# A change to a kernel

A Trainium2 kernel in Tile. Each change is traced through the code before it is run; then its result is given, and at the end why.

## The inputs

From the reference program:

~~~python
D_MODEL = 2048
BATCH = 1
SEQ = 256
DEPTH = 2
N_MEM = 256
N_MIXERS = 2
N_DIFF_LAYERS = (DEPTH + 1) // 2
N_MLA_LAYERS = DEPTH // 2
ROPE_THETA = 500000.0
Q_BLOCK = 128
EPS = 1e-6
DA_HEAD_DIM = 128
DA_HEADS = D_MODEL // (2 * DA_HEAD_DIM)
DA_ROT = DA_HEAD_DIM // 4
MLA_NOPE = 128
MLA_ROPE = 64
MLA_V = 128
MLA_HEADS = D_MODEL // MLA_V
MLA_Q_LORA = D_MODEL // 4
MLA_KV_LORA = D_MODEL // 4
CA_HEADS = 4
CA_HEAD_DIM = 128
D_FF = 4 * D_MODEL
kernel_name = "hybrid_diffattn_mla_memxattn_sqrelu"
_drawn_inputs = setup_inputs
def setup_inputs(seed: int = 0) -> dict:
    key = jax.random.key(seed)
    ks = jax.random.split(key, 22)
    D = D_MODEL
    return {
        "x": _normal(ks[0], (BATCH, SEQ, D), 1.0),
        "mem": _normal(ks[1], (BATCH, N_MEM, D), 1.0),
        "positions": jnp.broadcast_to(jnp.arange(SEQ, dtype=jnp.int32), (BATCH, SEQ)),
        "attn_norm": _gain(ks[2], (DEPTH, D)),
        "cross_norm": _gain(ks[3], (DEPTH, D)),
        "mlp_norm": _gain(ks[4], (DEPTH, D)),
        "mem_norm": _gain(ks[5], (D,)),
        "final_norm": _gain(ks[6], (D,)),
        "da_wqkv": _normal(ks[7], (N_DIFF_LAYERS, D, 3 * D), D ** -0.5),
        "da_lambda": _normal(ks[8], (N_DIFF_LAYERS, 4, DA_HEAD_DIM), 0.1),
        "da_subln": _gain(ks[9], (N_DIFF_LAYERS, 2 * DA_HEAD_DIM)),
        "da_wo": _normal(ks[10], (N_DIFF_LAYERS, D, D), D ** -0.5),
        "mla_wdown": _normal(ks[11], (N_MLA_LAYERS, D, MLA_Q_LORA + MLA_KV_LORA + MLA_ROPE), D ** -0.5),
        "mla_q_norm": _gain(ks[12], (N_MLA_LAYERS, MLA_Q_LORA)),
        "mla_kv_norm": _gain(ks[13], (N_MLA_LAYERS, MLA_KV_LORA)),
        "mla_wuq": _normal(ks[14], (N_MLA_LAYERS, MLA_Q_LORA, MLA_HEADS * (MLA_NOPE + MLA_ROPE)), MLA_Q_LORA ** -0.5),
        "mla_wukv": _normal(ks[15], (N_MLA_LAYERS, MLA_KV_LORA, MLA_HEADS * (MLA_NOPE + MLA_V)), MLA_KV_LORA ** -0.5),
        "mla_wo": _normal(ks[16], (N_MLA_LAYERS, MLA_HEADS * MLA_V, D), (MLA_HEADS * MLA_V) ** -0.5),
        "ca_wq": _normal(ks[17], (DEPTH, D, CA_HEADS * CA_HEAD_DIM), D ** -0.5),
        "ca_wkv": _normal(ks[18], (DEPTH, D, 2 * CA_HEADS * CA_HEAD_DIM), D ** -0.5),
        "ca_wo": _normal(ks[19], (DEPTH, CA_HEADS * CA_HEAD_DIM, D), (CA_HEADS * CA_HEAD_DIM) ** -0.5),
        "mlp_wup": _normal(ks[20], (DEPTH, D, D_FF), D ** -0.5),
        "mlp_wdown": _normal(ks[21], (DEPTH, D_FF, D), D_FF ** -0.5),
    }
def setup_inputs(seed=0):
    import zlib
    import numpy as np
    out = dict(_drawn_inputs(seed))
    spreads = {}
    factors = {'cross_norm': 8.0,
     'mlp_norm': 2.703,
     'mem_norm': 8.0,
     'final_norm': 2.789,
     'da_subln': 3.83,
     'mla_q_norm': 8.0,
     'mla_kv_norm': 8.0}
    for name, (base, spread) in spreads.items():
        noise = np.random.default_rng([zlib.crc32(name.encode()), seed]).standard_normal(out[name].shape)
        drawn = base * np.exp(spread * noise) if base else spread * noise
        out[name] = __import__('jax').numpy.asarray(drawn.astype(out[name].dtype))
    for name, factor in factors.items():
        out[name] = (out[name] * factor).astype(out[name].dtype)
    return out
~~~

## The kernel

This version passes the check below. Parts that the changes do not touch are left out, as marked.

~~~python
import math
from contextlib import ExitStack
import numpy as np
import concourse.bass as bass
import concourse.tile as tile
from concourse import mybir
from concourse._compat import with_exitstack
F32 = mybir.dt.float32
F32R = mybir.dt.float32r
I32 = mybir.dt.int32
AF = mybir.ActivationFunctionType
ALU = mybir.AluOpType
AX = mybir.AxisListType
P = 128
D = 2048
S = 256
NT = 2
CH = 512
# ... lines 19 to 23 left out
EVS = 7
# ... lines 25 to 35 left out
def trunk(ctx, tc, x, xT, mem, memT, positions, gcols, gfinal, lam_vecs, consts, W, out):
    nc = tc.nc
    def pool(name, bufs, space=None):
        kw = {"space": space} if space else {}
        return ctx.enter_context(tc.tile_pool(name=name, bufs=bufs, **kw))
    keep = pool("keep", 1)
    wraw = pool("wraw", RAWS)
    whalf = pool("whalf", 4)
    units = pool("units", 12)
    work = pool("work", 2)
# ... lines 46 to 48 left out
    def nm(s):
        serial[0] += 1
        return f"{s}_{serial[0]}"
    def unit():
        return units.tile([P, 2, 4, S], F32R, tag="unit", name=nm("unit"))
    def bank(tag="ax"):
        return banks.tile([P, CH], F32, tag="bank", name=nm(tag))
# ... lines 56 to 77 left out
                self.waits = None
                self.ready = clock[0] + d
        def due(self):
            if self.waits is not None:
                if not self.waits.done:
                    return math.inf
                self.waits = None
                self.ready = clock[0]
            return self.ready
    def pump():
        while True:
            now = [t for t in side if t.due() <= clock[0]]
            if not now:
                return
            min(now, key=lambda t: (t.ready, t.serial)).step()
    def need(tasks):
        for task in tasks:
            while not task.done:
                nxt = min(side, key=lambda t: (t.due(), t.serial))
                clock[0] = max(clock[0], nxt.due())
                nxt.step()
    class Held:
        def __init__(self, tile):
            self.tile = tile
            self.tasks = []
        def run(self, gen):
            self.tasks.append(Task(gen))
            return self
        def get(self, half, kk, t):
            return self.tile[:, half, kk, t * P : (t + 1) * P]
        def __getitem__(self, i):
            return self.tile[i]
    def side_bank():
        while not free_banks[0]:
            yield 0.5
        free_banks[0] -= 1
        return bank()
    def give_back():
        free_banks[0] += 1
    def mmul(o, stationary, moving, start, stop, alone=True):
        n = 1
        for d in moving.shape[1:]:
            n *= d
        clock[0] += max(0.11, n / 2400 + 0.0133)
        return nc.tensor.matmul(o, stationary, moving, start=start, stop=stop, skip_group_check=not alone)
    def flip(o, src):
        clock[0] += 0.109
        nc.tensor.transpose(o, src, ident)
    def f32(ap):
        return ap.bitcast(F32)
    def load(dst, src, queue=None):
        tc.keep_in_program_order((queue or nc.sync).dma_start(dst, src))
# ... lines 130 to 135 stand in the diff
        raw = raw_tile()
        n = 4 * width
        m = n // loads
        for i in range(loads):
            load(raw[:, i * m : (i + 1) * m], src[:, i * m : (i + 1) * m], queue)
        return halves_of(raw, n, pieces)
    class split_pieces:
# ... lines 143 to 148 stand in the diff
            if at == 0:
# ... lines 150 to 156 stand in the diff
        split = split_pieces(raw, n, pieces)
        for _ in range(pieces):
            split.next()
        return split.halves
    plan = []
    ready = []
    begun = []
    AHEAD = 4
    def fill():
        while len(ready) < AHEAD and plan:
            job = plan.pop(0)
            if callable(job) and job not in begun:
                job.begin()
            if plan and callable(plan[0]):
                begun.append(plan[0])
                plan[0].begin()
            if callable(job):
                ready.append(job())
            else:
                name, i, width = job
                ready.append(split_weights(W[name][i, :, : 4 * width], width))
    taken = [0]
    hooks = {}
    def take():
        fill()
        got = ready.pop(0)
        fill()
        taken[0] += 1
        if taken[0] in hooks:
            for hook in hooks[taken[0]]:
                hook()
        return got
    def unit_part(o, a, h, hi, lo, t, first, last):
        width = o.shape[-1]
        for k in range(2):
            kk = 2 * h + k
            ah, al = a.get(0, kk, t), a.get(1, kk, t)
            wh = hi[:, k * width : (k + 1) * width]
            wl = lo[:, k * width : (k + 1) * width]
            mmul(o, ah, wh, first and kk == 0, False)
            mmul(o, ah, wl, False, False)
            mmul(o, al, wh, False, last and kk == 3)
        pump()
    def matmul_chunk(acts, width=CH, turns=False):
        ps = [bank("mm") for _ in range(NT)]
        n = len(acts)
        def part(u, h, hi, lo, t):
            unit_part(ps[t][:, :width], acts[u], h, hi, lo, t, u == 0, u == n - 1)
        def ready_unit(u):
            need(acts[u].tasks)
        for u in range(n - 2 if turns else n):
            for h, (hi, lo) in enumerate(take()):
                ready_unit(u)
                for t in range(NT):
                    part(u, h, hi, lo, t)
        if turns:
# ... lines 213 to 215 left out
            for t in range(NT):
                for p in parts:
                    part(*p, t)
        return ps
    def chunk_T(acts, dst):
        ps = [bank("mm") for _ in range(2)]
# ... lines 222 to 229 left out
                        at = slice(k * CH + i * P, k * CH + (i + 1) * P)
                        ah, al = acts[u][:, 0, kk, :], acts[u][:, 1, kk, :]
                        first = u == 0 and kk == 0 and i % 2 == 0
                        last = u == n - 1 and kk == 3 and i % 2 == 1
                        mmul(o, hi[:, at], ah, first, False, False)
                        mmul(o, hi[:, at], al, False, False, False)
                        mmul(o, lo[:, at], ah, False, last, False)
                pump()
        def task():
            for p in range(2):
                pair_T(dst, p, ps[p])
            yield T_TURN
        dst.run(task())
    def pair_T(dst, p, ps):
        hi = dst[:, 0, 2 * p : 2 * p + 2, :]
        src = ps.rearrange("p (h q) -> p h q", h=2)
        nc.scalar.copy(hi, src)
        nc.vector.tensor_tensor(dst[:, 1, 2 * p : 2 * p + 2, :], src, f32(hi), ALU.subtract)
    def mm3(o, sh, sl, mh, ml, start, stop):
        mmul(o, sh, mh, start, False)
        mmul(o, sh, ml, False, False)
        mmul(o, sl, mh, False, stop)
    const = work.tile([P, NC_], F32, tag="ev", name="const", padded_shape=[P, CH], bufs=EVS)
    g = keep.tile([P, NG], F32, name="g")
    pos = keep.tile([P, NT], I32, name="pos")
    lamv = work.tile([P, 4, P], F32, tag="ev", name="lamv", bufs=EVS)
    xs = [keep.tile([P, D], F32, name=f"x{t}") for t in range(NT)]
    identr = keep.tile([P, P], F32R, name="identr")
    ident = f32(identr)
    maskr = keep.tile([P, P], F32R, name="maskr")
    mhalf = keep.tile([P, 1], F32, name="mhalf")
    nc.vector.memset(mhalf, -0.5)
    def split(dst, t, src):
        n = src.shape[1]
        hi = dst[:, 0, :n, t * P : (t + 1) * P]
        nc.scalar.copy(hi, src)
        nc.vector.tensor_tensor(dst[:, 1, :n, t * P : (t + 1) * P], src, f32(hi), ALU.subtract)
    def scaled(src, cols):
        tmp = work.tile([P, 4, P], F32, tag="ev", name=nm("xg"), bufs=EVS)
        nc.vector.tensor_tensor(tmp, src, cols.unsqueeze(2).broadcast_to([P, 4, P]), ALU.mult)
        return tmp
    def transpose4(src, pt):
        for k in range(4):
            flip(pt[:, k * P : (k + 1) * P], src[:, k * P : (k + 1) * P])
        return pt.rearrange("p (k t) -> p k t", k=4)
    def given_unit(src, u, gcol, pieces=None):
        dst = Held(unit())
        rows = raw_tile().rearrange("p (k t) -> p k t", t=S)
        for k, n in ((0, 1), (1, 1), (2, 2)) if pieces else ((0, 2), (2, 2)):
            load(rows[:, k : k + n], src[:, 4 * u + k : 4 * u + k + n, :])
            if pieces and k == 0:
                load(g, gcols)
            for i in range(k, k + n):
# ... lines 283 to 293 stand in the diff
        nc.vector.tensor_scalar(r[:, :n], ss, 1.0 / count, EPS, ALU.mult, ALU.add)
        nc.gpsimd.tensor_tensor(r[:, :n], r[:, :n], mhalf.broadcast_to([P, n]), ALU.pow)
        return r
    def row_norm(ss, count):
        tot = small.tile([P, 1], F32, tag="tot", name=nm("tot"))
        nc.vector.tensor_reduce(tot, ss, AX.X, ALU.add)
        return rsqrt_mean(tot, 1, count)
    def times(r, c, keep_name):
        o = small.tile([P, 1], F32, tag="times", name=nm(keep_name))
        nc.vector.tensor_scalar(o, r, c, None, ALU.mult)
        return o
    class Stream:
        def __init__(self, gcol):
            self.gcol = gcol
            self.units = {}
            self.ss = [small.tile([P, 4], F32, tag="ss", name=nm("ss"), bufs=6) for _ in range(NT)]
        def feed(self, c, t, ps):
            if c not in self.units:
                self.units[c] = Held(unit())
            xc = xs[t][:, c * CH : (c + 1) * CH]
            def task():
                sum_squares(self.ss[t][:, c : c + 1], xc)
                yield T_ADD
                pt = transpose4(xc, ps)
                split(self.units[c], t, scaled(pt, g[:, self.gcol + 4 * c : self.gcol + 4 * c + 4]))
                yield T_TURN
            self.units[c].run(task())
        def done(self):
            self.rstd = [row_norm(self.ss[t], D)[:, 0:1] for t in range(NT)]
            return [self.units[c] for c in range(4)]
    class Forms(Stream):
        def __init__(self, gcol):
            super().__init__(gcol)
            self.raw = [raw_tile().rearrange("p (k t) -> p k t", t=P) for _ in range(NT)]
            self.forms = {}
        def form(self, key):
            if key not in self.forms:
                self.forms[key] = Held(unit().rearrange("p a k (h t) -> p a (k h) t", t=P))
            return self.forms[key]
        def pieces(self, key):
            f = self.form(key)
            return f.tasks, lambda half, kk: f[:, half, kk]
        def halves(self, key, x, src):
            f = self.form(key)
            hi = f[:, 0, 4 * x : 4 * x + 4]
            nc.scalar.copy(hi, src)
            nc.vector.tensor_tensor(f[:, 1, 4 * x : 4 * x + 4], src, f32(hi), ALU.subtract)
        def feed(self, c, t, ps):
            xc = xs[t][:, c * CH : (c + 1) * CH]
            def task():
                sum_squares(self.ss[t][:, c : c + 1], xc)
                yield T_ADD
                pt = transpose4(xc, ps)
                rows = self.raw[t][:, 4 * c : 4 * c + 4]
                cols = g[:, self.gcol + 4 * c : self.gcol + 4 * c + 4]
                nc.vector.tensor_tensor(rows, pt, cols.unsqueeze(2).broadcast_to([P, 4, P]), ALU.mult)
# ... lines 350 to 352 left out
        def sums(self):
# ... lines 354 to 356 left out
            for x in range(2):
                views = [self.raw[t][:, 8 * h + 4 * x : 8 * h + 4 * x + 4] for t in range(NT) for h in range(2)]
# ... lines 359 to 361 left out
        def sums_of(self, x, a11, a12, a21, a22):
            for key, o, p, q, op in (
                ("s1", a22, a21, a22, ALU.subtract), ("s3", a21, a11, a21, ALU.subtract),
                ("s2", a22, a22, a11, ALU.subtract), ("s4", a12, a12, a22, ALU.add),
            ):
                nc.vector.tensor_tensor(o, p, q, op)
                self.halves(key, x, o)
                yield
        def done(self):
            self.rstd = [row_norm(self.ss[t], D)[:, 0:1] for t in range(NT)]
            keys = ("s1", "s2", "s3", "s4")
            task = Task(self.sums())
            for key in keys:
                self.form(key).tasks.append(task)
            return self
        def unit_of(self, u):
            return FormUnit(self, u)
    class GivenForms(Forms):
        def __init__(self, units):
            self.units = units
            self.forms = {}
            task = Task(self.sums())
            for key in ("s1", "s2", "s3", "s4"):
                self.form(key).tasks.append(task)
        def sums(self):
            for x in range(2):
                rows = f32(unit()).rearrange("p a k t -> p (a k) t")
                for h in range(2):
                    part = self.units[2 * h + x].tile
                    in_turn(nc.vector.tensor_tensor(rows[:, 4 * h : 4 * h + 4], f32(part[:, 0]), f32(part[:, 1]), ALU.add))
                    yield T_TURN
                views = [rows[:, 4 * h : 4 * h + 4, t * P : (t + 1) * P] for t in range(NT) for h in range(2)]
                for _ in self.sums_of(x, *views):
                    yield T_TURN
        def pieces(self, key):
            if key in self.forms:
                return super().pieces(key)
            t, h = key
            return [], lambda half, kk: self.units[2 * h + kk // 4].get(half, kk % 4, t)
    class FormUnit:
        def __init__(self, forms, u):
            self.tiles = [forms.form((t, u // 2)) for t in range(NT)]
            self.at = 4 * (u % 2)
            self.tasks = [k for f in self.tiles for k in f.tasks]
        def get(self, half, kk, t):
            return self.tiles[t][:, half, self.at + kk]
    def add_residual(t, c, ps):
        xc = xs[t][:, c * CH : (c + 1) * CH]
        nc.vector.tensor_tensor(xc, xc, ps, ALU.add)
    def evacuate(ps, scale):
        e = work.tile([P, CH], F32, tag="ev", name=nm("ev"), bufs=EVS)
        nc.scalar.activation(e[:, : ps.shape[1]], ps, AF.Copy, scale=scale)
        return e
    def rope(view, cos, sin, heads, half):
        a, b = view[:, :, 0:half], view[:, :, half : 2 * half]
# ... lines 417 to 430 stand in the diff
                yield 0.5
            e = evacuate(ps, scale() if given else scale)
            if rot:
                cos, sin, heads, half = rot
                rope(e.rearrange("p (h d) -> p h d", h=heads), cos, sin, heads, half)
            yield T_ROT + given_wait if rot else T_EV
            b = ps
            if spare:
                b = yield from side_bank()
            split(dst, t, transpose4(e, b))
            if spare:
                give_back()
            yield T_TURN
        dst.run(task())
    def values(ps, t, scale, dst):
        hi = dst[:, 0, 2 * t : 2 * t + 2, :].rearrange("p a b -> p (a b)")
        lo = dst[:, 1, 2 * t : 2 * t + 2, :].rearrange("p a b -> p (a b)")
        if scale is None:
            nc.scalar.copy(hi, ps)
            nc.vector.tensor_tensor(lo, ps, f32(hi), ALU.subtract)
            return
        nc.scalar.activation(hi, ps, AF.Copy, scale=scale)
        nc.vector.scalar_tensor_tensor(lo, ps, scale, f32(hi), ALU.mult, ALU.subtract)
    def val(v, half, kb, lo, n):
        return v[:, half, 2 * kb : 2 * kb + 2, :].rearrange("p a b -> p (a b)")[:, lo : lo + n]
    def softmax(sb, n, scale=None):
        w = CH // n
        nmax = small.tile([P, 4], F32, tag="nmax", name=nm("nmax"))
        ssum = small.tile([P, 4], F32, tag="ssum", name=nm("ssum"))
        pr = work.tile([P, CH], F32, tag="ev", name=nm("p"), bufs=EVS)
        nc.vector.tensor_reduce(nmax[:, :n], sb.rearrange("p (n k) -> p n k", n=n), AX.X, ALU.max, negate=True)
        if scale is not None:
            nc.vector.tensor_scalar(nmax[:, :n], nmax[:, :n], scale, None, ALU.mult)
        for i in range(n):
            nc.scalar.activation(
                pr[:, i * w : (i + 1) * w], sb[:, i * w : (i + 1) * w], AF.Exp,
                bias=nmax[:, i : i + 1], scale=1.0 if scale is None else scale, accum_out=ssum[:, i : i + 1],
            )
        rs = small.tile([P, 4], F32, tag="rsum", name=nm("rsum"))
        nc.vector.reciprocal(rs[:, :n], ssum[:, :n])
        return pr, rs
    def prob_T(src, n, pt):
        for i in range(n):
            flip(pt[:, i * P : (i + 1) * P], src[:, i * P : (i + 1) * P])
        o = raw_tile().bitcast(F32R)[:, : 2 * CH].rearrange("p (a c) -> p a c", a=2)
        nc.scalar.copy(o[:, 0, : n * P], pt[:, : n * P])
        nc.vector.tensor_tensor(o[:, 1, : n * P], pt[:, : n * P], f32(o[:, 0, : n * P]), ALU.subtract)
        return o
    def scores(sb, blocks, nk, t, causal):
        m = len(blocks)
        view = sb[:, : m * nk].rearrange("p (m k) -> p m k", m=m)
        masked = causal and nk == P
# ... lines 483 to 492 left out
    def attend4(score_pairs, inputs, v, dst, causal, row_scale=None):
        pTs = [raw_tile().bitcast(F32R).rearrange("p (a b c d) -> p a b c d", a=2, b=2, c=2) for _ in range(2)]
        def probs(t, heads, nk):
            sb = yield from side_bank()
            scores(sb, [score_pairs(h, nk) for h in heads], nk, t, False)
            if causal:
                view = sb[:, : len(heads) * nk].rearrange("p (m k) -> p m k", m=len(heads))[:, :, t * P :]
                nc.vector.tensor_tensor(view, view, f32(maskr).unsqueeze(1).broadcast_to([P, len(heads), P]), ALU.add)
            pr, rs = softmax(sb, len(heads), row_scale and row_scale[t])
            nc.vector.tensor_tensor(
                pr.rearrange("p (h k) -> p h k", k=nk), pr.rearrange("p (h k) -> p h k", k=nk),
                rs[:, : len(heads)].unsqueeze(2).broadcast_to([P, len(heads), nk]), ALU.mult,
# ... lines 505 to 508 left out
            for p in range(heads[0] // 2, heads[-1] // 2 + 1):
                at = (2 * p - heads[0]) * nb
                src = pt[:, at : at + 2 * nb].rearrange("p (h b) q -> p h b q", b=nb)
                hi = pTs[p][:, 0, :, :nb, t * P : (t + 1) * P]
                nc.scalar.copy(hi, src)
                nc.vector.tensor_tensor(pTs[p][:, 1, :, :nb, t * P : (t + 1) * P], src, f32(hi), ALU.subtract)
# ... lines 515 to 565 left out
    def attend_diff(q, k, v, dst, coef, subcols, slack):
        def block(t, heads, out):
            nk = (t + 1) * P
            sb = yield from side_bank()
            comps = [s for h in heads for s in (2 * h, 2 * h + 1)]
            scores(sb, [[(q, s, k[:, 0, s, :nk], k[:, 1, s, :nk])] for s in comps], nk, t, True)
            n = 2 * len(heads)
            pr, rs = softmax(sb, n)
            nc.vector.tensor_tensor(rs[:, :n], rs[:, :n], coef[:, :n], ALU.mult)
            a = work.tile([P, S], F32, tag="a", name=nm("a"))
            for i in range(len(heads)):
# ... lines 577 to 579 left out
                nc.vector.tensor_scalar(ai, p1, rs[:, 2 * i + 1 : 2 * i + 2], None, ALU.mult)
                nc.vector.scalar_tensor_tensor(ai, p0, rs[:, 2 * i : 2 * i + 1], ai, ALU.mult, ALU.add)
# ... lines 582 to 591 left out
            for i, h in enumerate(heads):
# ... lines 593 to 598 left out
        def normed(t, blocks, out):
# ... lines 600 to 602 left out
            ss = small.tile([P, 2], F32, tag="ss2", name=nm("ss2"))
# ... lines 604 to 606 left out
            os = work.tile([P, CH], F32, tag="ev", name=nm("os"), bufs=EVS)
            for h in range(2):
                nc.scalar.activation(os[:, h * S : (h + 1) * S], po[:, h * S : (h + 1) * S], AF.Copy, scale=r[:, h : h + 1])
            yield T_NORM + slack
            pt = transpose4(os, po)
            for i in range(4):
                hi = dst[:, 0, i, t * P : (t + 1) * P]
                nc.scalar.activation(hi, pt[:, i], AF.Copy, scale=subcols[:, i : i + 1])
                nc.vector.scalar_tensor_tensor(dst[:, 1, i, t * P : (t + 1) * P], pt[:, i], subcols[:, i : i + 1], f32(hi), ALU.mult, ALU.subtract)
# ... lines 616 to 640 left out
        plan.extend(j for line in mlp_lines[l] for item in line for j in item.jobs)
# ... lines 642 to 654 left out
    class Seven:
# ... lines 656 to 659 left out
        def __init__(self, name, chunk, b=None):
            self.name, self.chunk, self.b = name, chunk, b
            self.raw = {}
# ... lines 663 to 665 left out
        def fetch(self, i, j, x):
            raw = raw_tile()
            load(raw, self.source(i, j, x))
            return raw
        def begin(self, p, x):
            r, other = self.raw, None
# ... lines 672 to 678 left out
            if other is not None:
                in_turn(nc.vector.tensor_tensor(r[p, x], r[p, x], other, ALU.add))
        def added(self, o, block, x):
            tc.keep_in_program_order(nc.gpsimd.dma_start(o, self.source(*block, x), accum_op=ALU.add))
        def spent(self, p, x):
            if p in self.ADDED:
                after, block = self.ADDED[p]
                self.raw[after, x] = self.raw[p, x]
                self.added(self.raw[p, x], block, x)
        def job(self, p, x):
            def run():
                split = split_pieces(self.raw[p, x], 4 * CH, 2)
# ... lines 691 to 698 left out
        def products(self, a, u, copied, out):
            p, x = u
            tasks, form = a.pieces(self.A[p])
# ... lines 702 to 716 left out
            def add(o, p, q, op=ALU.add):
                nc.vector.tensor_tensor(o, p, q, op)
            def row(tag):
                return work.tile([P, CH], F32, tag="ev", name=nm(tag), bufs=EVS)
            c, b = copied, self.banks
            if p in ("p1", "p5"):
                c[p] = row(p)
                nc.scalar.copy(c[p], o)
            elif p == "p2":
                out(0, 0, o, row("r"))
            elif p == "p6":
                u2, c22 = c["p1"], c["p5"]
                u3, c12 = row("u3"), row("c12")
                add(u2, b["p6"], u2)
                add(c12, b["p3"], u2, ALU.subtract)
                out(0, 1, c12, c12)
                add(u3, b["p7"], u2)
                add(c22, c22, u3, ALU.subtract)
                out(1, 1, c22, c22)
                c["u3"] = u3
            elif p == "p4":
                u3 = c["u3"]
                add(u3, b["p4"], u3)
                out(1, 0, u3, u3)
    class Chained(Seven):
        def begin(self, p, x):
            r = self.raw
            if p in self.B:
                r[p, x] = self.fetch(*self.B[p], x)
            elif p == "p5":
                r[p, x], r["p7", x] = r["p1", x], self.fetch(0, 1, x)
                in_turn(nc.vector.tensor_tensor(r[p, x], r[p, x], r["p7", x], ALU.add))
        def spent(self, p, x):
            if p == "p5":
                self.added(self.raw["p7", x], (1, 1), x)
# ... lines 752 to 773 left out
        line, rest = first[:6], first[6:] + rest
        pairs = []
        held = None
# ... lines 777 to 783 left out
                    pairs.append(("p4", held))
            held = by["p4"]
        extra = len(rest) - len(pairs) - 5
        for n, (p, (x0, x1)) in enumerate(pairs):
            line.append(x0)
            if p == "p3" and extra > 0 and n > 6:
                line.append(rest.pop(0))
                extra -= 1
            line += [x1, rest.pop(0)]
        line += rest[:2] + held + rest[2:]
        return line, down(MLP_BLOCKS - 1)
    mlp_lines = {l: mlp_line(l) for l in range(2)}
    def diff_line(gi):
        values_of = lambda g: [("da_wqkv", 12 * g + 8 + u, CH) for u in range(4)]
        others = values_of(0) if gi == 0 else [("da_wo", 4 * c + gi - 1, CH) for c in range(4)]
        others = [Item(None, None, [job]) for job in others + values_of(gi + 1)]
        seven = Chained("da_wqkv", 3 * (gi + 1)).items()
        line, others = (others[:1], others[1:]) if gi else (others[:2], others[2:])
        for n in (1, 1, 1, 0, 1, 2, 1) if gi else (1, 1, 0, 0, 1, 2, 1):
            line += seven[:2] + others[:n]
            del seven[:2], others[:n]
        return line
    diff_lines = [diff_line(gi) for gi in range(3)]
    plan_k("da_wqkv", 8)
    for line in diff_lines:
        plan.extend(j for item in line for j in item.jobs)
    plan_rows("da_wo", 2)
    plan_k("ca_wkv0", 4)
    plan_rows("da_wo", 3)
    plan_cross(0)
    plan_mlp(0)
    plan_k("mla_wdown", 8, 3 * P)
    plan_k("mla_wdown_end", 4, 320)
    def plan_q(gi):
        plan.append(("mla_uq_rope", gi, 256))
        plan.append(("mla_uq", gi, CH))
    plan_q(0)
    for gi in range(4):
        if gi > 1:
            plan_rows("mla_wo", gi - 2)
        if gi == 0:
            plan_q(1)
        plan_k("mla_ukv", 2, start=2 * gi)
        if 0 < gi < 3:
            plan_q(gi + 1)
    plan_rows("mla_wo", 2)
    plan_k("ca_wkv1", 4)
    plan_rows("mla_wo", 3)
    plan_cross(1)
    plan_mlp(1)
    first = raw_tile()
    for i in range(4):
        load(first[:, i * CH : (i + 1) * CH], W["da_wqkv"][0][:, i * CH : (i + 1) * CH], nc.scalar)
# ... lines 837 to 843 stand in the diff
        nc.tensor.matmul(idle, blank[:, :P], blank, start=True, stop=True)
# ... lines 845 to 850 stand in the diff
        if 0 < u < 3:
            ready.append(split_weights(W["da_wqkv"][u], CH, loads=2))
            plan.pop(0)
    posf = keep.tile([P, NT], F32, name="posf")
    cos = keep.tile([P, NT, NF], F32, name="cos")
    sin = keep.tile([P, NT, NF], F32, name="sin")
    ang, turn = (
        work.tile([P, 4, 32], F32, tag=f"rope{i}", name=n, bufs=1)
        .rearrange("p a b -> p (a b)")[:, : NT * NF].rearrange("p (t f) -> p t f", t=NT)
        for i, n in enumerate(("ang", "turn"))
    )
    lp = work.tile([P, 2, P], F32, tag="a", name="lp")
    ls = keep.tile([P, 2], F32, name="ls")
    coef = keep.tile([P, 4], F32, name="coef")
    gsub = keep.tile([P, 4], F32, name="gsub")
    gq = keep.tile([P, 4], F32, name="gq")
    def x_pieces(at, n):
        for t, c in [(t, c) for t in range(NT) for c in range(4)][at : at + n]:
            xc = xs[t][:, c * CH : (c + 1) * CH]
            load(xc, x[t * P : (t + 1) * P, c * CH : (c + 1) * CH])
            sum_squares(norm.ss[t][:, c : c + 1], xc)
    def first_norm():
        x_pieces(6, 2)
        load(lamv, lam_vecs)
        norm.rstd = [row_norm(norm.ss[t], D)[:, 0:1] for t in range(NT)]
        da_scales.append(keep2(norm.rstd, SC_DA, "rq"))
        da_scales.append(keep2(norm.rstd, 1.0, "r1"))
        lambdas()
    def tables():
        nc.vector.tensor_copy(posf, pos)
        for t in range(NT):
            nc.vector.tensor_scalar(ang[:, t], const[:, C_FREQ : C_FREQ + NF], posf[:, t : t + 1], None, ALU.mult)
        MAGIC = 1.5 * 2.0**23
        PI_LE = 3.1415925
        nc.vector.tensor_scalar(turn, ang, 1.0 / (2.0 * math.pi), MAGIC, ALU.mult, ALU.add)
        nc.vector.tensor_scalar(turn, turn, MAGIC, None, ALU.subtract)
        for part in (6.28125, 0.0019350051879882812, 2.0 * math.pi - 6.28125 - 0.0019350051879882812):
            nc.vector.scalar_tensor_tensor(ang, turn, -part, ang, ALU.mult, ALU.add)
        nc.vector.tensor_scalar(ang, ang, PI_LE, -PI_LE, ALU.min, ALU.max)
        nc.scalar.activation(sin, ang, AF.Sin)
        nc.vector.tensor_scalar(turn, ang, math.pi / 2.0, -2.0 * math.pi, ALU.is_gt, ALU.mult)
        nc.vector.scalar_tensor_tensor(ang, ang, math.pi / 2.0, turn, ALU.add, ALU.add)
        nc.vector.tensor_scalar(ang, ang, PI_LE, -PI_LE, ALU.min, ALU.max)
        nc.scalar.activation(cos, ang, AF.Sin)
        nc.scalar.copy(identr, const[:, C_ID : C_ID + P])
        nc.scalar.copy(maskr, const[:, C_MASK : C_MASK + P])
    def lambdas():
        lv = lamv.rearrange("p (a b) d -> p a b d", b=2)
        nc.vector.tensor_tensor(lp, lv[:, :, 0, :], lv[:, :, 1, :], ALU.mult)
        nc.vector.tensor_reduce(ls, lp, AX.X, ALU.add)
        nc.scalar.activation(ls, ls, AF.Exp)
        nc.vector.memset(coef, 1.0)
        nc.vector.tensor_tensor(coef[:, 1:2], ls[:, 1:2], ls[:, 0:1], ALU.subtract)
        nc.vector.tensor_scalar(coef[:, 1:2], coef[:, 1:2], -LAMBDA_INIT, None, ALU.add)
        nc.vector.tensor_copy(coef[:, 3:4], coef[:, 1:2])
        for i in range(2):
            nc.vector.tensor_scalar(gq[:, 2 * i : 2 * i + 2], g[:, G_Q + 2 * i : G_Q + 2 * i + 2], SC_MLA, None, ALU.mult)
            nc.vector.tensor_scalar(gsub[:, 2 * i : 2 * i + 2], g[:, G_SUB : G_SUB + 2], 1.0 - LAMBDA_INIT, None, ALU.mult)
    mem_rstd = []
    def mem_norm():
        for t in range(NT):
            ss = small.tile([P, 4], F32, tag="ss", name=nm("ss"), bufs=6)
            rows = raw_tile()
# ... lines 914 to 917 left out
            k = keep.tile([P, 1], F32, name=nm("memr"))
            nc.vector.tensor_copy(k, r[:, 0:1])
            mem_rstd.append(k)
    def keep2(rs, scale, tag):
        o = []
        for t in range(NT):
            k = small.tile([P, 1], F32, tag=tag, name=nm(tag), bufs=4)
            nc.vector.tensor_scalar(k, rs[t], scale, None, ALU.mult)
            o.append(k)
        return o
    def mem_keys(m):
        mk = Held(unit())
        ps = matmul_chunk(m)
        for t in range(NT):
            heads_T(ps[t], t, mem_rstd[t], mk)
# ... lines 933 to 935 left out
        ps = matmul_chunk(m, turns=True)
# ... lines 937 to 960 left out
        held = ahead.pop(0) + project_kv(0)
# ... lines 962 to 988 left out
    def mlp(l, norm, gnext):
# ... lines 990 to 993 left out
        def out(b, c, t, src, r, wait):
# ... lines 995 to 997 left out
            def task():
                nc.scalar.activation(r, src, AF.Relu, scale=rstd[t])
# ... lines 1000 to 1006 left out
        def finish_chunk(of, ps, nxt):
            for t in range(NT):
                if of.kind == "up":
                    r = work.tile([P, CH], F32, tag="ev", name=nm("ev"), bufs=EVS)
# ... lines 1011 to 1019 left out
        def run(line, nxt=None):
# ... lines 1021 to 1045 left out
        line, end = mlp_lines[l]
# ... lines 1047 to 1057 left out
    da_scales = []
    made = []
    def tables_in():
        load(const, consts)
        load(pos, positions)
        x_pieces(0, 2)
    def forms_of_x():
        made.append(GivenForms(acts))
    hooks[1] = (tables_in,)
    hooks[2] = (lambda: x_pieces(2, 2), tables, forms_of_x,)
    hooks[3] = (lambda: x_pieces(4, 2),)
    hooks[4] = (first_norm,)
    hd = DA_ROT // 2
    def rotation(t):
        return cos[:, t, :hd], sin[:, t, :hd], 4, hd
    def chunk_steps(units_in, finish):
        n = len(units_in)
        ps = [bank("mm") for _ in range(NT)]
        for u, act in enumerate(units_in):
            need(act.tasks)
            for h, (hi, lo) in enumerate(take()):
                for t in range(NT):
                    unit_part(ps[t], act, h, hi, lo, t, u == 0, u == n - 1)
            if u == n - 1:
                finish(ps)
            yield
    def value_steps(dst):
        def finish(ps):
            v = unit()
            for t in range(NT):
                values(ps[t], t, da_scales[1][t], v)
            dst.append(v)
        yield from chunk_steps(acts, finish)
    def output_steps(o):
        for c in range(4):
            def finish(ps):
                for t in range(NT):
                    add_residual(t, c, ps[t])
            yield from chunk_steps([o], finish)
    def rotated_T(src, r, t, i, dst, free):
        nc.scalar.activation(r, src, AF.Copy, scale=da_scales[i][t])
        rope(r.rearrange("p (h d) -> p h d", h=4), *rotation(t))
        def task():
            yield T_ROT + 4.0
            while not free():
                yield 0.5
            b = yield from side_bank()
            split(dst, t, transpose4(r, b))
            give_back()
            yield T_TURN
        dst.run(task())
    def attend_group(q, k, v, slack):
        o = Held(unit())
        attend_diff(q, k, lambda: v[0] if v else None, o, coef, gsub, slack)
        return o
    q, k = Held(unit()), Held(unit())
# ... lines 1114 to 1120 stand in the diff
        o = attend_group(q, k, v, 5.0)
        nq, nk, nv = Held(unit()), Held(unit()), []
        other = value_steps(v) if gi == 0 else output_steps(before)
        other_then = value_steps(nv)
        def produced(t, c, src, r, o=o, pair=(nq, nk)):
            rotated_T(src, r, t, c, pair[c], lambda: all(task.done for task in o.tasks))
        for item in line:
            if item.of is not None:
                item.of.products(made[0], item.u, copied, produced)
            elif next(other, 0) == 0:
                next(other_then)
        next(other_then, 0)
        q, k, v, before = nq, nk, nv, o
    free_banks[0] += 1
    o = attend_group(q, k, v, 0.0)
    m = []
    def memory_unit(c):
        if c == 1:
            mem_norm()
        m.append(given_unit(memT, c, G_MEM))
    project_group(before, each=memory_unit)
    mk = mem_keys(m)
    norm = Stream(G_CROSS)
    project_group(o, norm)
    norm = cross(0, norm, m, mk)
    norm = mlp(0, norm, G_ATTN + 16)
# ... lines 1147 to 1152 stand in the diff
        for t in range(NT):
            nc.scalar.activation(es[t][:, at : at + n], ps[t][:, lo : lo + n], AF.Copy, scale=rk[t])
    def latent(es, gcols):
        dst = Held(unit())
        def task(t):
            yield T_LAT
            b = yield from side_bank()
            split(dst, t, scaled(transpose4(es[t], b), gcols))
            give_back()
            yield T_TURN
        for t in range(NT):
            ss = small.tile([P, 1], F32, tag="ssl", name=nm("ssl"))
            sum_squares(ss, es[t])
            r = rsqrt_mean(ss, 1, CH)
            nc.scalar.activation(es[t], es[t], AF.Copy, scale=r[:, 0:1])
            dst.run(task(t))
        return dst
    def latent_rows():
        return [work.tile([P, CH], F32, tag="ev", name=nm("lat"), bufs=EVS) for _ in range(NT)]
    eq, ekv = latent_rows(), latent_rows()
    ps = matmul_chunk(acts, LAT)
    latent_piece(eq, 0, ps, 0, LAT)
    ps = matmul_chunk(acts, LAT)
    latent_piece(eq, LAT, ps, 0, CH - LAT)
    latent_piece(ekv, 0, ps, CH - LAT, 2 * LAT - CH)
    cq = latent(eq, gq)
    ps = matmul_chunk(acts, 320)
# ... lines 1180 to 1186 stand in the diff
    ckv = latent(ekv, g[:, G_KV : G_KV + 4])
    def shared_key():
        for t in range(NT):
            e = ropes[t]
            rope(e[:, 0:1, 0:64], cos[:, t, hd:], sin[:, t, hd:], 1, hm)
            nc.vector.tensor_copy(e[:, 1, 64:128], e[:, 0, 0:64])
        yield T_ROT
        b = yield from side_bank()
        for t in range(NT):
            pt = b[:, 2 * t * P : 2 * (t + 1) * P]
            for i in range(2):
                flip(pt[:, i * P : (i + 1) * P], ropes[t][:, i, :])
        for t in range(NT):
            split(krope, t, b[:, 2 * t * P : 2 * (t + 1) * P].rearrange("p (k t) -> p k t", k=2))
        give_back()
        yield T_TURN
    def project_q(gi):
        qr, q = Held(unit()[:, :, :2]), Held(unit())
        ps = matmul_chunk([cq], 256)
        def rotated(ps):
            es = []
            for t in range(NT):
                e = evacuate(ps[t][:, :256], 1.0)
                rope(e[:, :256].rearrange("p (h d) -> p h d", h=4), cos[:, t, hd:], sin[:, t, hd:], 4, hm)
                es.append(e)
            yield T_ROT
            b = yield from side_bank()
            for t in range(NT):
                pt = b[:, 2 * t * P : 2 * (t + 1) * P]
                for i in range(2):
                    flip(pt[:, i * P : (i + 1) * P], es[t][:, i * P : (i + 1) * P])
            for t in range(NT):
                split(qr, t, b[:, 2 * t * P : 2 * (t + 1) * P].rearrange("p (k t) -> p k t", k=2))
            give_back()
            yield T_TURN
        qr.run(rotated(ps))
        if gi == 0:
            krope.run(shared_key())
        chunk_T([cq], q)
        return [qr, q]
    def project_kv(gi):
        k, v = Held(unit()), unit()
        chunk_T([ckv], k)
        ps = matmul_chunk([ckv])
        for t in range(NT):
            values(ps[t], t, None, v)
        return [k, v]
    def attend_latent(held, o):
        qr, q, k, v = held
        attend4(
            lambda h, nk: [
                (q, h, k[:, 0, h, :nk], k[:, 1, h, :nk]),
                (qr, h // 2, krope[:, 0, h % 2, :nk], krope[:, 1, h % 2, :nk]),
# ... lines 1240 to 1247 left out
    ss = [small.tile([P, 4], F32, tag="ss", name=nm("ss"), bufs=6) for _ in range(NT)]
    def finish(c, t, ps):
        cc = slice(c * CH, (c + 1) * CH)
        sum_squares(ss[t][:, c : c + 1], xs[t][:, cc])
        if c < 3:
            nc.gpsimd.tensor_tensor(xs[t][:, cc], xs[t][:, cc], gf[:, cc], ALU.mult)
            return
        r = row_norm(ss[t], D)
        for i in (3, 0, 1, 2):
            cc = slice(i * CH, (i + 1) * CH)
            y = xs[t][:, cc]
            if i == 3:
                nc.vector.scalar_tensor_tensor(y, y, r[:, 0:1], gf[:, cc], ALU.mult, ALU.mult)
            elif i == 2:
                nc.vector.tensor_scalar(y, y, r[:, 0:1], None, ALU.mult)
            else:
                nc.scalar.activation(y, y, AF.Copy, scale=r[:, 0:1])
# ... lines 1265 to 1335 left out
~~~

## The check

Each version is built for the chip and then run in the instruction-level simulator with its race detector on. The run must end, and the outputs must be finite and agree with the reference within bounds. A version can fail by a data race, a semaphore race, a deadlock, NaN or inf, wrong values, a read of memory that it has not written, or a refusal by the build. The simulator fills memory that was never written with NaN and refuses most reads of bytes that still belong to an earlier tile. Tile gives a tile its slot at its first write; tiles of one tag take their slots in the order in which the code first writes them, while other ready work may be reordered; a deadlock over slots is found when the kernel is built.

## Change 1, to the kernel above

~~~diff
--- before.py
+++ after.py
@@ -130,6 +130,8 @@
     def in_turn(ins):
         tc.stamp_issue_order_token(ins.ins, "weights")
         return ins
+    def opening(ins):
+        tc.stamp_issue_order_token(ins.ins, "opening")
     def raw_tile():
         return wraw.tile([P, 4 * CH], F32, tag="raw", name=nm("raw"))
     def split_weights(src, width, pieces=2, loads=1, queue=None):
@@ -143,6 +145,7 @@
         def __init__(self, raw, n, pieces):
             self.raw, self.n, self.m, self.i = raw, n, n // pieces, 0
             self.halves = []
+            self.placed = None
         def next(self):
             m, i = self.m, self.i
             at = i * m % (self.n // 2)
@@ -150,7 +153,9 @@
                 self.halves.append([whalf.tile([P, 2 * CH], F32R, tag=tag, name=nm(tag)) for tag in ("whi", "wlo")])
             hi, lo = (w[:, at : at + m] for w in self.halves[-1])
             r = self.raw[:, i * m : (i + 1) * m]
-            nc.scalar.copy(hi, r)
+            cast = nc.scalar.copy(hi, r)
+            if self.placed:
+                self.placed(cast)
             in_turn(nc.vector.tensor_tensor(lo, r, f32(hi), ALU.subtract))
             self.i += 1
     def halves_of(raw, n=4 * CH, pieces=2):
@@ -283,11 +288,13 @@
                 if pieces:
                     pieces.next()
                 raw, hi, gain = rows[:, i], dst[:, 0, i], g[:, gcol + 4 * u + i : gcol + 4 * u + i + 1]
-                nc.scalar.activation(hi, raw, AF.Copy, scale=gain)
+                part = nc.scalar.activation(hi, raw, AF.Copy, scale=gain)
+                if pieces:
+                    opening(part)
                 nc.vector.scalar_tensor_tensor(dst[:, 1, i], raw, gain, f32(hi), ALU.mult, ALU.subtract)
         return dst
     def sum_squares(acc, src):
-        junk = work.tile([P, CH], mybir.dt.bfloat16, tag="junk", name=nm("junk"), bufs=1)
+        junk = work.tile([P, CH], mybir.dt.bfloat16, tag="a", name=nm("junk"))
         nc.scalar.activation(junk[:, : src.shape[1]], src, AF.Square, accum_out=acc)
     def rsqrt_mean(ss, n, count, extra=None):
         r = small.tile([P, 4], F32, tag="rs", name=nm("rs"))
@@ -417,14 +424,13 @@
         c = cos.unsqueeze(1).broadcast_to([P, heads, half])
         s = sin.unsqueeze(1).broadcast_to([P, heads, half])
         m = [work.tile([P, heads, half], F32, tag=f"rope{i}", name=nm("rope"), padded_shape=[P, 4, 32], bufs=1) for i in range(2)]
-        n = [work.tile([P, heads, half], F32, tag=f"rope{i + 2}", name=nm("rope"), padded_shape=[P, 4, 32], bufs=1) for i in range(2)]
         e = nc.gpsimd
-        e.tensor_tensor(m[0], a, c, ALU.mult)
+        e.tensor_tensor(m[0], a, s, ALU.mult)
         e.tensor_tensor(m[1], b, s, ALU.mult)
-        e.tensor_tensor(n[0], b, c, ALU.mult)
-        e.tensor_tensor(n[1], a, s, ALU.mult)
-        e.tensor_tensor(a, m[0], m[1], ALU.subtract)
-        e.tensor_tensor(b, n[0], n[1], ALU.add)
+        e.tensor_tensor(a, a, c, ALU.mult)
+        e.tensor_tensor(b, b, c, ALU.mult)
+        e.tensor_tensor(a, a, m[1], ALU.subtract)
+        e.tensor_tensor(b, b, m[0], ALU.add)
     def heads_T(ps, t, scale, dst, rot=None, spare=False, given=None, given_wait=0.0):
         def task():
             while given and not given():
@@ -837,7 +843,7 @@
     plan.pop(0)
     warm = keep.tile([P, 1], F32, name="warm")
     nc.scalar.activation(warm, mhalf, AF.Exp)
-    blank = work.tile([P, CH], mybir.dt.bfloat16, tag="junk", name="blank", bufs=1)
+    blank = work.tile([P, CH], mybir.dt.bfloat16, tag="a", name="blank")
     nc.vector.memset(blank, 0.0)
     idle = bank()
     for _ in range(WARM):
@@ -845,6 +851,7 @@
     acts = []
     norm = Stream(G_ATTN)
     pieces = split_pieces(first, 4 * CH, 4)
+    pieces.placed = opening
     ready.append(pieces.halves)
     for u in range(4):
         acts.append(given_unit(xT, u, G_ATTN, pieces if u == 0 else None))
@@ -1114,7 +1121,7 @@
     for i, dst in enumerate((q, k)):
         ps = matmul_chunk(acts)
         for t in range(NT):
-            heads_T(ps[t], t, lambda i=i, t=t: da_scales[i][t], dst, rotation(t), given=lambda: da_scales, given_wait=8.0 if i else 12.0, spare=True)
+            heads_T(ps[t], t, lambda i=i, t=t: da_scales[i][t], dst, rotation(t), given=lambda: da_scales, given_wait=8.0 if i else 12.0 + 3.0 * t, spare=True)
     v, before, copied = [], None, {}
     free_banks[0] -= 1
     for gi, line in enumerate(diff_lines):
@@ -1147,6 +1154,7 @@
     acts = norm.done()
     rk = keep2(norm.rstd, 1.0, "r1")
     hm = MLA_ROPE // 2
+    kraw = raw_tile()
     krope = Held(raw_tile().bitcast(F32R)[:, : 4 * S].rearrange("p (a k t) -> p a k t", a=2, k=2))
     LAT = 3 * P
     def latent_piece(es, at, ps, lo, n):
@@ -1180,7 +1188,7 @@
     latent_piece(ekv, 2 * LAT - CH, ps, 0, 2 * P)
     ropes = []
     for t in range(NT):
-        e = work.tile([P, 2, P], F32, tag="a", name=nm("kr"))
+        e = kraw[:, 2 * t * P : 2 * (t + 1) * P].rearrange("p (k d) -> p k d", k=2)
         nc.vector.memset(e, 0.0)
         nc.scalar.activation(e[:, 0, 0:64], ps[t][:, 2 * P : 2 * P + 64], AF.Copy, scale=rk[t])
         ropes.append(e)
~~~

### Trace

1. The hunks in order.
 - `opening(ins)` stamps an issue-order token named "opening".
 - `split_pieces` gains `placed` and calls it on the ScalarE cast.
 - `given_unit` stamps its ScalarE activation when `pieces` is given.
 - `sum_squares` moves `junk` from tag "junk" (one slot) to tag "a" (pool default, two slots).
 - `rope` drops tags "rope2" and "rope3" and works in place on `a` and `b`.
 - `blank` moves to tag "a".
 - `pieces.placed = opening` is set for the first weights.
 - The first q chunk waits `12.0 + 3.0 * t`.
 - `kraw` is a new raw tile, and the `kr` tiles of tag "a" become views of it.

2. Does the "opening" token make a cycle? `pieces` has four pieces of 512 columns over `first`. In `given_unit` with `pieces`, i runs 0, 1, 2, 3, and each trip emits `pieces.next()` (cast i) and then activation i. The stamped order is cast 0, act 0, cast 1, act 1, up to cast 3, act 3, all on ScalarE. Cast i needs only `first` columns i*512 to i*512+511, loaded through `nc.scalar`, and a half tile. Pieces 0 and 1 fill `halves[0]`, and pieces 2 and 3 fill `halves[1]`. That is two of four `whalf` slots per tag, so no cast waits on a matmul. Act i needs `rows` and `g`; the `g` load is emitted at k == 0, before its use. Nothing earlier in the chain depends on a later member.

3. Is the callable bound correctly? `self.placed` is an instance attribute holding a plain function, so `self.placed(cast)` passes one argument. Other `split_pieces` objects get None in `__init__`. `opening` reads `ins.ins`, as `in_turn` does. It returns nothing, and neither call site uses a return. `opening` is defined before any call.

4. The sizes of tag "a". `junk` and `blank` are 512 bf16, 1024 bytes per partition. `a` is 256 F32, 1024 bytes, and `lp` is 2 × 128 F32, 1024 bytes. The slot does not grow, and three one-slot tags vanish, so SBUF use falls. `nc.tensor.matmul(idle, blank[:, :P], blank, ...)` reads only what the memset wrote over the whole tile.

5. Order at the start of tag "a": `blank`, then the junks of `x_pieces`, then `lp` in `lambdas`. `blank` is freed after the warm matmuls, which need only the memset and `idle`. Each junk is written once and never read, so it is freed by its own activation. `lp` is written by `tensor_tensor` and read by `tensor_reduce` at once. No waiting slot holder depends on a later first write.

6. Can a junk wait for ever behind two live `a` tiles in `attend_diff`? `block` writes `a` after the softmax, and its transposes come later. Two blocks can hold both slots, while `normed` or `mem_norm` emits a junk. That junk waits for the transposes that read the two `a` tiles. Their inputs are `a`, `ident` and a destination bank. The block already owns `sb` from `side_bank()`, and `prob_T(src, n, pt)` takes its bank as an argument. The call in lines 582 to 591 is left out. If `sb` is the destination, the transposes need no new bank, and the junk then likely gets its slot.

7. The opposite case has to be named: a transpose into a new bank that is given back only by a `normed` whose junk waits on that same `a` would close a cycle. No printed line shows such a bank request in `block`. Third blocks already wait for these transposes, so their progress without a later `a` write is needed by the tag's two slots in any event. This stays a residual doubt over deadlock; the printed lines do not establish it.

8. `rope` by algebra. `m[0] = a*s` and `m[1] = b*s` are taken before either operand changes. Then `a = a*c`, `b = b*c`, `a = a - m[1]` gives ac − bs, and `b = b + m[0]` gives bc + as. That is the removed code's result.

9. Is the in-place work ordered and legal? GpSimd operands are SBUF tiles: `e`, `r`, or the `kraw` view. The Trainium skill's GPSIMD page warns that consecutive Pool instructions do not synchronise the eight cores. Here each operation reads the same partitions it writes, so each core meets only its own output, and Tile also adds dependencies on the tiles. Input and output patterns are identical, so an element is read before it is replaced. `rope0` and `rope1` have one slot each, freed by the two last operations; the next call's `m[0]` waits for `b + m[0]`, which waits on nothing later.

10. `ang` and `turn` share those two tags. Their last uses are in `tables`, emitted in full at hook 2, before any rotation reads `cos` and `sin`. The tags drain in order.

11. The wait `12.0 + 3.0 * t`: both q tasks evacuate once `da_scales` is non-empty, filled at hook 4. `e` for t = 1 then lives 3 model units longer. A 512-wide chunk is 96 matmuls of about 0.227, about 21.8 units. At most four `e` tiles plus `const` and `lamv` make six of seven "ev" slots. The two `side_bank()` requests are only spread further apart.

12. `kraw` bytes: `e` for t = 0 covers columns 0–255, and for t = 1 columns 256–511. Each is memset whole, then `e[:, 0, 0:64]` is written, rotated, and copied into `e[:, 1, 64:128]`. `flip` reads `ropes[t][:, i, :]` for i = 0, 1, all covered by the memset. The remaining 1536 columns are never read. The rearrange gives [P, 2, 128], as `rope` and the copies expect.

13. Can `kraw` jam the raw tag? Its first write is the memset after the 320-wide chunk; `krope` is first written later, in `shared_key`, so order holds. Raws already in flight are the four ahead, `mla_uq_rope` onwards. At that point the 320 chunk's halves are consumed by emitted matmuls that need no `kraw`, so the next two jobs split and release raws. `project_q`'s rope chunk needs `cq`, whose latent tasks use `eq` and a side bank, not `kraw`. `kraw` is released by the flips of `shared_key`, started by `krope.run(shared_key())`. RAWS is left out, but the wait chain shown does not return to `kraw`.

14. While `kraw` waits, `ps` of the 320 chunk is held, because its 64 rope columns are copied into `e`. The raws that must free first need only splits into `whalf`, not a bank, so this adds no cycle.

15. Weighing: values, coverage and space close. The riskiest new access is `junk` in tag "a" beside the attention `a` tiles; `sb = yield from side_bank()`, which gives the block its own bank before `a`, is the line that most nearly closes it, with the transposes themselves unseen. The forecast is a pass, with a deadlock over tag "a" or the raw tag as the main alternative.

Verdict before the run: it passes the check (chance of passing: 77 in 100).

### Result

The version passed the check.

## Why change 1 passed

A near version deadlocked:

~~~text
DeadlockException: Deadlock detected!
Tile junk_2008_10393 (needed by I-10394, InstActivation from kernel.py::298) is waiting for a slot of tag 'a' of pool 'work' (bufs=2); all of that tag's slots are held by kr_2004_10385, kr_2005_10388.
Tile whi_2018_10412 (needed by I-10414, InstTensorCopy from kernel.py::156) is waiting for a slot of tag 'whi' of pool 'whalf' (bufs=4); all of that tag's slots are held by whi_1995_10317, whi_1997_10321, whi_2000_10351, whi_2002_10355.
If the tiles on a line above must be live at the same time, raise bufs= for their tag or give some of them another tag.
  line 1340, in kernel: nc, arrays = build(*_layout(inputs))
[cut]
~~~

From that version to this one:

~~~diff
--- before.py
+++ after.py
@@ -1155,4 +1155,5 @@
     rk = keep2(norm.rstd, 1.0, "r1")
     hm = MLA_ROPE // 2
+    kraw = raw_tile()
     krope = Held(raw_tile().bitcast(F32R)[:, : 4 * S].rearrange("p (a k t) -> p a k t", a=2, k=2))
     LAT = 3 * P
@@ -1188,5 +1189,5 @@
     ropes = []
     for t in range(NT):
-        e = work.tile([P, 2, P], F32, tag="a", name=nm("kr"))
+        e = kraw[:, 2 * t * P : 2 * (t + 1) * P].rearrange("p (k d) -> p k d", k=2)
         nc.vector.memset(e, 0.0)
         nc.scalar.activation(e[:, 0, 0:64], ps[t][:, 2 * P : 2 * P + 64], AF.Copy, scale=rk[t])
~~~

The place most easily broken is tag "a" of pool `work`, two slots. `sum_squares` now takes its scratch there: `junk = work.tile(..., tag="a", ...)`. In the near version both `kr` tiles took that tag too. The message says `kr_2004_10385` and `kr_2005_10388` held both slots while `junk_2008_10393` waited.

In the code the `kr` tiles are memset in the loop before `ckv = latent(ekv, ...)`, which calls `sum_squares(ss, es[t])`. Their last readers are the flips in `shared_key`, which starts only from `krope.run(shared_key())` in `project_q`. So both stay live across the junk of that latent.

The message does not print why the flips cannot go first. Likely it is the bank order: the latent's transposes, which need `r` from the junk's sum, take a bank of tag "bank" ahead of `shared_key`. The `whi` line of the message is likely a follower.

`e = kraw[:, 2 * t * P : ...]`, with `kraw = raw_tile()`, takes both buffers out of tag "a", so that junk no longer waits for them. The deciding rule is in the message: the slots of one tag are all held. In the kernel before the change, junk had its own tag "junk", which protected the same `kr` lines.

On a chip. No chip run of this version is shown, and a pass in the simulator leaves that open.

The trace in hindsight. The right outcome came without the main reason. Step 15 was decisive, but it named the attention `a` tiles as the riskiest neighbours; steps 12 to 14 treat `kraw` as a new load on the raw tag and do not ask what tag "a" would do with two `kr` tiles live across `latent(ekv, ...)`. Recounted: 96 matmuls, about 21.8 units, 1536 unread columns.

Steps 6 and 7 rested on left-out lines of `block`, step 13 on the unprinted `RAWS`. The pass settles both doubts for the build: no deadlock over tag "a" or the raw tag.

To carry over. When scratch is moved into a shared tag, list the tag's long-lived tiles, find the last reader of each, and check whether the scratch is first written, and needed, before that reader can run.
